# A change to a kernel

A Trainium2 kernel in Tile. Each change is traced through the code before it is run; then its result is given, and at the end why.

## The inputs

From the reference program:

~~~python
D_MODEL = 2048
BATCH = 1
SEQ = 256
DEPTH = 1
RMS_EPS = 1e-6
RWKV_WIDTH = D_MODEL // 2
RWKV_HEAD = 64
RWKV_HEADS = RWKV_WIDTH // RWKV_HEAD
DECAY_RANK = 64
AAA_RANK = 64
GATE_RANK = 160
RWKV_GN_EPS = 64e-5
S5_WIDTH = D_MODEL // 2
S5_GROUP = 16
S5_GROUPS = S5_WIDTH // S5_GROUP
S5_STATE = 64
DT_MIN = 1e-3
DT_MAX = 1e-1
N_GROUPS = 4
EXPERTS_PER_GROUP = 8
N_EXPERTS = N_GROUPS * EXPERTS_PER_GROUP
TOP_K_INNER = 2
D_EXPERT = D_MODEL // 4
RWKV_SPLITS = [RWKV_WIDTH, 2 * RWKV_WIDTH, 3 * RWKV_WIDTH, 3 * RWKV_WIDTH + DECAY_RANK, 3 * RWKV_WIDTH + DECAY_RANK + AAA_RANK]
RWKV_COLS = 3 * RWKV_WIDTH + DECAY_RANK + AAA_RANK + GATE_RANK
IN_SPLITS = [RWKV_COLS, RWKV_COLS + S5_WIDTH, RWKV_COLS + S5_WIDTH + D_MODEL]
IN_COLS = RWKV_COLS + S5_WIDTH + 2 * D_MODEL
kernel_name = "hybrid_rwkv7_s5_hmoe_block"
~~~

The reference program's inputs, by name, type and shape:

~~~text
x: float32 [1, 256, 2048]
norm_mix_g: float32 [1, 2048]
w_in: float32 [1, 2048, 8480]
rwkv_mu: float32 [1, 3360]
rwkv_w0: float32 [1, 1024]
rwkv_w_up: float32 [1, 64, 1024]
rwkv_a0: float32 [1, 1024]
rwkv_a_up: float32 [1, 64, 1024]
rwkv_g_up: float32 [1, 160, 1024]
rwkv_k_k: float32 [1, 1024]
rwkv_k_a: float32 [1, 1024]
rwkv_r_k: float32 [1, 16, 64]
rwkv_ln_w: float32 [1, 1024]
rwkv_ln_b: float32 [1, 1024]
rwkv_w_out: float32 [1, 1024, 2048]
s5_lam_re: float32 [1, 64, 64]
s5_lam_im: float32 [1, 64, 64]
s5_log_step: float32 [1, 64]
s5_b_re: float32 [1, 64, 64, 16]
s5_b_im: float32 [1, 64, 64, 16]
s5_c_re: float32 [1, 64, 16, 64]
s5_c_im: float32 [1, 64, 16, 64]
s5_d: float32 [1, 1024]
s5_w_glu_v: float32 [1, 1024, 2048]
s5_w_glu_g: float32 [1, 1024, 2048]
w_out: float32 [1, 2048, 2048]
norm_ffn_g: float32 [1, 2048]
router_group_w: float32 [1, 2048, 4]
router_group_b: float32 [1, 4]
router_expert_w: float32 [1, 2048, 32]
router_expert_b: float32 [1, 32]
moe_w_gate: float32 [1, 32, 2048, 512]
moe_w_up: float32 [1, 32, 2048, 512]
moe_w_down: float32 [1, 32, 512, 2048]
norm_final_g: float32 [2048]
~~~

## The kernel

This version passes the check below. Parts that the changes do not touch are left out, as marked.

~~~python
import math
from contextlib import ExitStack
import concourse.bass as bass
import concourse.tile as tile
from concourse import mybir
from concourse.masks import make_identity
from concourse._compat import with_exitstack
F32 = mybir.dt.float32
F32R = mybir.dt.float32r
I32 = mybir.dt.int32
AF = mybir.ActivationFunctionType
OP = mybir.AluOpType
AX = mybir.AxisListType
PSUM = bass.MemoryType.PSUM
DRAM = bass.MemoryType.DRAM
T = 256
# ... lines 17 to 23 stand in the diff
MAGIC = 12582912.0
TWO_PI = 2.0 * math.pi
PC = {}
_o = 0
for _n, _w in (("mixg", 16), ("ffng", 16), ("mu", 27), ("w0", 8), ("a0", 8), ("kk", 8), ("ka", 8),
               ("rk", 8), ("lnw", 8), ("lnb", 8), ("sd", 8), ("lre", 32), ("lim", 32), ("lst", 32)):
    PC[_n] = _o
    _o += _w
NPC = _o
class Timeline:
# ... lines 34 to 38 left out
    def place(self, tag, bufs, t):
        r = self.ring.setdefault(tag, [])
        r.append(t.tensor.name)
        if len(r) > bufs:
            old = r.pop(0)
            self.base[r[-1]] = max([0.0] + [e for d in (self.wr, self.rd) for e, _ in d.get(old, {}).values()])
# ... lines 45 to 78 left out
    def emit(self, op):
# ... lines 80 to 82 left out
        if op.fn not in (None, AF.Copy, AF.Identity, AF.Square, AF.Abs, self.table):
# ... lines 84 to 96 left out
    def do(self, op):
        if self.rec is None:
            return self.emit(op)
        self.rec.append(op)
# ... lines 101 to 103 left out
class Paced:
    def __init__(self, eng, kind, tl):
        self._e, self._k, self._tl = eng, kind, tl
    def __getattr__(self, name):
        f = getattr(self._e, name)
        def g(*a, **k):
            aps = [x for x in a if hasattr(x, "tensor")]
            outs = [k[n] for n in ("out", "accum_out") if k.get(n) is not None]
            if "out" not in k:
                outs.append(aps.pop(0))
            ins = aps + [x for n, x in k.items() if n not in ("out", "accum_out") and hasattr(x, "tensor")]
# ... lines 115 to 126 left out
            elif self._k == "act":
                own = 0.1
                c = 0.085 + n * 0.84e-3 + 0.08 * sum(hasattr(k.get(x), "tensor") for x in ("scale", "bias"))
                fn = next((x for x in list(a) + list(k.values()) if isinstance(x, AF)), None)
# ... lines 131 to 138 left out
class Stream:
    def __init__(self, gen, tl, prio=0.0):
        self.gen, self.tl, self.prio, self.q, self.live, self.t = gen, tl, prio, [], True, None
    def head(self):
        while True:
            while self.q and self.q[0].eng is None:
# ... lines 145 to 148 left out
            try:
                d = next(self.gen)
# ... lines 151 to 155 left out
    def run(self):
        n = 1
        while self.q[0].eng == "pe" and n < len(self.q) and self.q[n].eng == "pe":
# ... lines 159 to 161 left out
        if self.t is None:
            self.t = max(self.tl.data(o) for o in self.q[:self.run()])
        return max(self.t, self.tl.clk[self.q[0].eng])
    def go(self):
        for _ in range(self.run()):
            self.tl.emit(self.q.pop(0))
        self.t = None
_BLOCKS = (["u%d" % j for j in range(8)] + ["lora", "xg"] + [c + str(j) for c in "rkv" for j in range(8)] +
# ... lines 170 to 176 stand in the diff
    ar = ctx.enter_context(tc.tile_pool(name="ar", bufs=1))
    psA = ctx.enter_context(ExitStack())
    pm = psA.enter_context(tc.tile_pool(name="pm", bufs=1, space=PSUM))
    sf = psA.enter_context(tc.tile_pool(name="sf", bufs=1))
    sw = psA.enter_context(tc.tile_pool(name="sw", bufs=1))
    pools = [sf]
    dr = ctx.enter_context(tc.tile_pool(name="dr", bufs=1, space=DRAM))
    cnt = [0]
    NA, NB, NW, NX = 18, 3, 2, 4
    live = [0]
# ... lines 187 to 190 left out
    def slot(name, dtype=F32):
# ... lines 192 to 194 left out
        return ar.tile([128, 2048], dtype, tag="a", bufs=NA, name=f"{name}_{cnt[0]}")
    def half(name, dtype=F32):
        cnt[0] += 1
        return ar.tile([128, 1024], dtype, tag="b", bufs=NB + 1, name=f"{name}_{cnt[0]}")
# ... lines 199 to 206 left out
    def stile(shape, tag, bufs=2, dtype=F32):
        cnt[0] += 1
        return pools[0].tile(shape, dtype, tag=tag, bufs=bufs, name=f"{tag}_{cnt[0]}")
# ... lines 210 to 213 left out
    ORDER = (["u0","u1","lora"]+r0[:4]+["u2"]+r0[4:8]+["u3"]+r0[8:]+["u4","xg","w32","u5"]+gb_[:5]+["u6"]+gb_[5:8]+["u7"]+r1+gb_[8:]+blocks("ga",16) + blocks("glu", 16) + blocks("ro", 8))
    for n in ORDER:
        if n == "w32":
            halves.append((win32, 512))
            continue
        w = wglu[int(n[3:])] if n[:3] == "glu" else wro[int(n[2:])] if n[:2] == "ro" else win[_BLOCKS.index(n)]
        halves += [(w[:, 0:1024], 1024), (w[:, 1024:2048], 1024)]
    for n in range(4):
        for kh in range(8):
            halves.append((wout[kh * 256:(kh + 1) * 256, n * 512:(n + 1) * 512].rearrange("(k p) c -> p k c", p=128), 1024))
# ... lines 224 to 234 stand in the diff
            self.t, self.used = {}, []
        def issue(self, upto=10 ** 6, spare=0):
            while self.n < min(upto, len(etiles)) and (self.more or room(1 + spare)):
                x_ = self.more > 0
                if x_:
                    self.more -= 1
# ... lines 241 to 248 stand in the diff
            self.issue(self.pos + 1)
            self.pos += 1
            t, x_ = self.t.pop(self.pos - 1)
            self.used.append(x_)
            return t
        def done(self):
            self.more += sum(self.used)
            free(len(self.used) - sum(self.used))
            self.used = []
            self.issue(spare=self.spare)
    xw = Experts()
    class Halves:
        def __init__(self):
            self.pos = self.nd = self.nh = self.ok = self.used = 0
            self.raw, self.hi, self.lo, self.free = {}, {}, {}, []
        def load(self, upto):
            while self.nd < min(upto, len(halves)):
                src, w = halves[self.nd]
                t = half("wr")
                d = t[:, :w] if len(src.shape) == 2 else t.rearrange("p (k c) -> p k c", k=2)
                nc.sync.dma_start(d, src)
# ... lines 270 to 279 left out
        def split(self, n):
# ... lines 281 to 283 left out
            act.copy(t[:, :w], raw[:, :w])
            self.hi[n] = t
            t, w = self.make(n, "wl")
            dve.tensor_tensor(t[:, :w], raw[:, :w], self.hi[n].bitcast(F32)[:, :w], op=OP.subtract)
            self.lo[n] = t
            self.nh += 1
            def f():
                self.free.append(clk["dve"])
                self.ok += 1
            ctl(f)
        def splits(self):
            while self.nh < len(halves):
                while self.nh > self.used + NW:
# ... lines 297 to 299 left out
        def upto(self, n):
            while self.nh < min(n, len(halves)):
                self.split(self.nh)
        def next(self):
            self.pos += 1
            return self.hi.pop(self.pos - 1), self.lo.pop(self.pos - 1)
# ... lines 306 to 309 left out
    def split(hi, lo, src):
        act.copy(hi, src)
        dve.tensor_tensor(lo, src, hi.bitcast(F32), op=OP.subtract)
    hv = Halves()
    def mm3(ps, w, a, start, stop):
        for i, (x_, y_) in enumerate(((0, 0), (0, 1), (1, 0))):
            pe.matmul(ps, lhsT=w[x_], rhs=a[y_], start=start and i == 0, stop=stop and i == 2)
    xt = [slot("x") for _ in range(2)]
# ... lines 318 to 321 left out
    prm = cp.tile([128, NPC], F32, name="prm")
    nc.gpsimd.dma_start(prm, par)
    def P(n, j=0, w=1):
        return prm[:, PC[n] + j:PC[n] + j + w]
    ident = cp.tile([128, 128], F32, name="ident")
    make_identity(nc, ident)
    jp = half("jp")[:, :128]
    pool.iota(jp, pattern=[[1, 128]], base=0, channel_multiplier=-1, allow_small_or_imprecise_dtypes=True)
    iot = cp.tile([128, T], F32, name="iot")
    pool.iota(iot, pattern=[[1, T]], base=0, channel_multiplier=0, allow_small_or_imprecise_dtypes=True)
# ... lines 332 to 347 stand in the diff
    act.activation(cst[:, 5:6], cst[:, 0:1], AF.Sqrt)
    c_rms, c_gn, c_magic, c_hpi = (cst[:, i:i + 1] for i in range(4))
    def pmm():
        cnt[0] += 1
        return tl.place("mm", 2, pm.tile([128, 512], F32, tag="mm", bufs=2, name=f"mm_{cnt[0]}"))
    def ps5():
        cnt[0] += 1
        return tl.place("s5", 3, pm.tile([128, 512], F32, tag="s5", bufs=3, name=f"s5_{cnt[0]}"))
# ... lines 356 to 358 left out
    hT = [[slot("hT", F32R) for _ in range(2)] for _ in range(2)]
    def hk(k):
        return [t[k // 8][:, (k % 8) * 256:(k % 8 + 1) * 256] for t in hT]
    ps = psd()
    for b in range(4):
        pe.transpose(ps[:8, b * 128:(b + 1) * 128], hsel[:, b], ident)
    dve.tensor_copy(hsel_t.rearrange("p a b -> p (a b)"), ps[:8])
    def rstd(ss, eps_ap, scale):
        r = stile([128, 1], "rs", 4)
# ... lines 368 to 374 stand in the diff
    dve.tensor_scalar(om_ka, P("ka", 0, 8), -1.0, 1.0, op0=OP.mult, op1=OP.add)
    banks = [pmm(), pmm()] + [psd() for _ in range(3)] + [ps5() for _ in range(3)]
    at = lambda k: banks[k // 4 * 2 + k % 2][:, k // 2 % 2 * T:(k // 2 % 2 + 1) * T]
    xs = [slot("sq") for _ in range(2)]
    for i in range(2):
        ss = stile([128, 4], "ss", 2)
        for h in range(2):
            act.activation(xs[i][:, h * 1024:(h + 1) * 1024], xt[i][:, h * 1024:(h + 1) * 1024], AF.Square,
                           accum_out=ss[:, h:h + 1])
            if h == 0:
                dve.tensor_scalar(ss[:, 2:3], ss[:, 0:1], 1.0 / D, RMS_EPS, op0=OP.mult, op1=OP.add)
        r = ss[:, 3:4]
        act.activation(r, ss[:, 1:2], AF.Sqrt, bias=ss[:, 2:3], scale=1.0 / D)
        dve.reciprocal(r, r)
        for g in range(4):
            cs = slice(g * 512, (g + 1) * 512)
            if i and g % 2:
                act.activation(xs[i][:, cs], xt[i][:, cs], AF.Copy, scale=r)
            else:
                dve.tensor_scalar(xs[i][:, cs], xt[i][:, cs], r, None, op0=OP.mult)
        for k in range(16):
            pe.transpose(at(k)[:, i * 128:(i + 1) * 128],
                         xs[i][:, k * 128:(k + 1) * 128], ident)
    for k in range(16):
        if k % 8 == 0:
            hv.upto(k // 8 + 1)
        ps = at(k)
        hi, lo = hk(k)
        act.activation(hi, ps, AF.Copy, scale=P("mixg", k))
        dve.scalar_tensor_tensor(lo, ps, P("mixg", k), hi.bitcast(F32), op0=OP.mult, op1=OP.subtract)
# ... lines 405 to 408 left out
    def evac(f):
        out_[0] += 1
        ctl(lambda: evs.append(f))
    def evacs():
        def f():
            out_[0] -= 1
        while True:
# ... lines 416 to 421 left out
    def finish(*names):
        ctl(lambda: done.update(names))
    def block(acts, ps, ncol=128):
        n, h = len(acts), 8 if ncol == 128 else 16
        for k in range(n):
            if k % h == 0:
                while hv.ok <= hv.pos:
                    yield "wait"
                w = hv.next()
# ... lines 431 to 437 left out
    def s5():
        Cc = slot("Cc")
        nc.gpsimd.dma_start(Cc, sc)
        c = {n: stile([128, 32], "c5" + n, 1) for n in
# ... lines 442 to 449 left out
        dve.tensor_scalar(n_, c["th"], 1.0 / TWO_PI, MAGIC, op0=OP.mult, op1=OP.add)
        dve.tensor_scalar(n_, n_, MAGIC, None, op0=OP.subtract)
        P1, P2, P3 = 6.28125, 0.0019350051879882812, 3.0199159819567e-07
        r_ = c["t1"]
        dve.scalar_tensor_tensor(r_, n_, -P1, c["th"], op0=OP.mult, op1=OP.add)
        dve.scalar_tensor_tensor(r_, n_, -P2, r_, op0=OP.mult, op1=OP.add)
        dve.scalar_tensor_tensor(r_, n_, -P3, r_, op0=OP.mult, op1=OP.add)
# ... lines 457 to 460 left out
        act.activation(c["cs"], c["t2"], AF.Sin, bias=c_hpi, scale=-1.0)
        dve.tensor_mul(c["cs"], c["cs"], c["rho"])
        dve.tensor_scalar(c["cs"], c["cs"], 1.0, None, op0=OP.subtract)
# ... lines 464 to 477 left out
        dve.tensor_scalar(c["f"], r_, 1.0 / TWO_PI, None, op0=OP.mult)
        dve.tensor_scalar(c["fh"], c["f"], MAGIC / 65536, None, op0=OP.add)
        dve.tensor_scalar(c["fh"], c["fh"], MAGIC / 65536, None, op0=OP.subtract)
# ... lines 481 to 487 left out
        krb = c["kr"][:, :, None].to_broadcast([128, 32, 32])
        kib = c["ki"][:, :, None].to_broadcast([128, 32, 32])
# ... lines 490 to 499 left out
        dve.scalar_tensor_tensor(CINv, CINv, -1.0, tv, op0=OP.mult, op1=OP.subtract)
# ... lines 501 to 508 left out
        def tables(q):
            E = ring[:, q % 3 * 512:q % 3 * 512 + 512].rearrange("p (a t) -> p a t", a=2)
            act.activation(E[:, 0], iot, AF.Copy, scale=c["fh"][:, q:q + 1])
            act.activation(E[:, 1], iot, AF.Identity, scale=c["f"][:, q:q + 1], bias=c_magic)
            dve.scalar_tensor_tensor(E[:, 0], E[:, 1], MAGIC, E[:, 0], op0=OP.subtract, op1=OP.subtract)
            dve.scalar_tensor_tensor(E[:, 0], iot, c["fl"][:, q:q + 1], E[:, 0], op0=OP.mult, op1=OP.subtract)
            act.activation(E[:, 1], E[:, 0], AF.Identity, bias=c_magic)
            dve.scalar_tensor_tensor(E[:, 0], E[:, 1], MAGIC, E[:, 0], op0=OP.subtract, op1=OP.subtract)
            act.activation(E[:, 1], E[:, 0], AF.Sin, scale=-TWO_PI)
            act.activation(E[:, 0], E[:, 0], AF.Abs)
            act.activation(E[:, 0], E[:, 0], AF.Sin, bias=c_hpi, scale=-TWO_PI)
# ... lines 520 to 531 left out
        def out_of(q, pA, pB, yp):
            qi = q % 4
            for i, (cv, r) in enumerate(((CRv, pA[:, :T]), (CRv, pB[:, T:]), (CINv, pB[:, :T]), (CINv, pA[:, T:]))):
                pe.matmul(yp[32 * qi:32 * qi + 32, :T], lhsT=cv[:, q], rhs=r, start=(i == 0), stop=(i == 3))
        def skip_of(kb, yp):
            dve.scalar_tensor_tensor(u_of(kb), u_of(kb), P("sd", kb), yp[:, :T], op0=OP.mult, op1=OP.add)
        Es, bus, prods, yps = {}, {}, {}, {}
        at = dict.fromkeys(("tab", "bu", "mul", "prod", "out"), 0)
# ... lines 540 to 543 left out
        def tabs():
            for q in range(32):
                while q > at["prod"] + 2:
# ... lines 547 to 550 left out
        def vec():
            for q in range(32):
                while at["tab"] <= q or at["bu"] <= q or q > at["out"] + 1:
# ... lines 554 to 558 left out
                dve.tensor_mul(V1.rearrange("p (a t) -> p a t", a=2), b3, E[:, 0:1].to_broadcast([128, 2, T]))
                dve.tensor_mul(V2.rearrange("p (a t) -> p a t", a=2), b3, E[:, 1:2].to_broadcast([128, 2, T]))
# ... lines 561 to 563 left out
                rho = c["rho"][:, q:q + 1].to_broadcast([128, T])
                dve.tensor_tensor_scan(V2[:, :T], rho, V1[:, :T], 0.0, op0=OP.mult, op1=OP.add)
                dve.tensor_tensor_scan(V2[:, T:], rho, V1[:, T:], 0.0, op0=OP.mult, op1=OP.add)
                z3 = V2.rearrange("p (a t) -> p a t", a=2)
                dve.tensor_mul(V1.rearrange("p (a t) -> p a t", a=2), z3, E[:, 0:1].to_broadcast([128, 2, T]))
                dve.tensor_mul(V2[:, :T], V2[:, :T], E[:, 1])
                dve.scalar_tensor_tensor(V2[:, T:], V2[:, T:], -1.0, E[:, 1], op0=OP.mult, op1=OP.mult)
# ... lines 571 to 573 left out
        def prod():
            for q in range(34):
                if q < 32:
                    while "u%d" % (q // 4) not in done or q > at["mul"] + 1:
# ... lines 578 to 582 left out
                if p >= 0:
                    while at["prod"] <= p:
# ... lines 585 to 595 left out
            for i in range(2):
                hs = slice(i * 1024, (i + 1) * 1024)
                act.activation(St["u"][:, hs], St["u"][:, hs], AF.Gelu_apprx_tanh)
                yield
            finish("z")
# ... lines 601 to 603 left out
    def s5_part(n):
        while "s5" not in St:
            yield "wait"
        yield from St["s5"][n]
    def need(n=1):
        while not room(n):
            yield "wait"
    def rwkv(hf):
        while "v%d" % (4 * hf + 3) not in done:
            yield "wait"
        while not room(5):
# ... lines 615 to 623 left out
        bcol = lambda b: slice((4 * hf + b) * 128, (4 * hf + b + 1) * 128)
        yield
        yield from need()
        KS = slot("KS")
        k1, k2 = KS[:, :1024], KS[:, 1024:]
        for b in B4:
            act.activation(blk(k1, b), blk(k_, b), AF.Square, scale=col("kk", b))
        yield
        pn = psd()
        for b in B4:
            pe.matmul(pn[:8, :T], lhsT=hsel[:, b], rhs=blk(k1, b), start=(b == 0), stop=(b == 3))
        yield
        nrm = stile([8, T], "nrm", 1)
# ... lines 637 to 641 left out
        yield from need()
# ... lines 643 to 653 left out
            dve.scalar_tensor_tensor(blk(k1, b), blk(k_, b), col("kk", b), pk[:, T:], op0=OP.mult, op1=OP.mult)
# ... lines 655 to 672 left out
        act.activation(PP, IP, AF.Exp, scale=-C0)
        yield
        act.activation(IP, IP, AF.Exp, scale=C0)
        sfac = stile([128, 4], "sfac")
        act.activation(sfac, fac, AF.Exp, scale=-C0)
        act.activation(mid, mid, AF.Exp, scale=C0)
# ... lines 679 to 711 left out
        for i, (src, c) in enumerate(((v_, 0), (v_, 1), (BK[:, :1024], 0), (BK[:, 1024:], 0))):
# ... lines 713 to 734 left out
        def scores(dst, c, which, mk):
            pss = [psd(), psd()]
            for x, (b, ki, a) in enumerate(which):
                for hp in range(2):
                    pr = slice(64 * hp, 64 * hp + 64)
# ... lines 740 to 762 left out
        for bb in range(4):
            pr = slice(32 * bb, 32 * bb + 32)
# ... lines 765 to 798 left out
        for c in range(2):
# ... lines 800 to 805 left out
            R = slot("R")
# ... lines 807 to 821 left out
            for bb in range(4):
                pr = slice(32 * bb, 32 * bb + 32)
# ... lines 824 to 835 left out
            if c == 0:
# ... lines 837 to 842 left out
                for hp in range(2):
                    pr = slice(64 * hp, 64 * hp + 64)
                    dve.tensor_mul(Sb[pr, :, pr], Sp[pr, 0:256].rearrange("p (b i) -> p b i", b=4),
                                   sfac[pr, :, None].to_broadcast([64, 4, 64]))
            yp = psd()
            for b in B4:
                yo = yp[:, 128 * b:128 * b + 128]
                for hp in range(2):
# ... lines 851 to 854 left out
                    pe.matmul(o, lhsT=VT[c][:, hs], rhs=rv(h, 1), start=False, stop=not c,
                              skip_group_check=True)
                if c:
                    pe.matmul(yo, lhsT=Sb[:, b], rhs=ar4[:, 2 * b + c, 1], start=False, stop=True,
                              skip_group_check=True)
# ... lines 860 to 906 left out
    def shift(dst, ps, mcol, M=128):
# ... lines 908 to 913 left out
    def front():
# ... lines 915 to 920 left out
        def put(n, ps):
# ... lines 922 to 928 left out
            elif n[0] == "g":
                i, j = "ab".index(n[1]), int(n[2:])
                act.copy(sgj(i, j), ps[:, :T])
# ... lines 932 to 937 left out
            else:
                ti, (hf, b) = "rkv".index(n[0]), divmod(int(n[1:]), 4)
                t, o = ((St["rk", hf], 0), (St["rk", hf], 1024), (St["vb", hf], 0))[ti]
                shift(t[:, o + b * T:o + (b + 1) * T], ps, 8 * ti + 4 * hf + b)
            finish(n)
# ... lines 943 to 946 left out
        def glu():
            while "z" not in done or not room(2):
                yield "wait"
            z = (slot("zh", F32R), slot("zl", F32R))
            for i in range(2):
                hs = slice(i * 1024, (i + 1) * 1024)
# ... lines 953 to 955 left out
            while not room(2):
# ... lines 957 to 962 left out
            def put(j, pv, pg):
                tg = stile([128, T], "tg")
# ... lines 965 to 967 left out
            for j in range(16):
                while out_[0] > 1:
                    yield "wait"
                pv, pg = pmm(), ps5()
                yield from block(zk, pv)
                yield from block(zk, pg)
                evac(lambda a=(j, pv, pg): put(*a))
            free(2)
        for n in ORDER:
# ... lines 977 to 979 left out
            if need:
                while out_[0] > 1 or not room(len(need)):
# ... lines 982 to 987 left out
            while out_[0] > 1:
                yield "wait"
            ps = pmm()
            yield from block([hk(k) for k in range(16)], ps, 32 if n == "w32" else 128)
# ... lines 992 to 994 left out
        yield from glu()
        while ("y", 1) not in done or not room(2):
            yield "wait"
        Y = (slot("Yh", F32R), slot("Yl", F32R))
        for i in range(2):
            hs = slice(i * 1024, (i + 1) * 1024)
# ... lines 1001 to 1003 left out
        while not room(4):
            yield "wait"
        mh = [[slot("mix", F32R) for _ in range(2)] for _ in range(2)]
        St["mix"] = lambda k: [t[k // 8][:, (k % 8) * T:(k % 8 + 1) * T] for t in mh]
        yk = [[t[:, k * T:(k + 1) * T] for t in Y] for k in range(8)]
        def put_mix(j, ps):
            tg = stile([128, T], "tg")
# ... lines 1011 to 1013 left out
        for j in range(16):
            if j % 2:
                ctl(lambda: xw.issue(min(xw.n + 1, 7)))
            while out_[0] > 1:
                yield "wait"
            ps = pmm() if j % 2 else ps5()
            yield from block(yk, ps)
            evac(lambda j=j, ps=ps: put_mix(j, ps))
        while out_[0]:
# ... lines 1023 to 1030 left out
    while main.live or main.q:
        behind = "at" in St and St["at"]["prod"] < 32 * (clk["dve"] - Z0) / (Z1 - Z0)
        for x_ in s5s:
            x_.prio = B_P if behind else B_S
        first = {}
        for x_ in streams:
            o = x_.head()
            if o is not None:
                t = x_.start()
                p = t - (B_Q * (x_ is not main) if o.eng == "pe" else x_.prio)
                if o.eng not in first or p < first[o.eng][0]:
                    first[o.eng] = (p, t, x_)
        best = min(first.values(), key=lambda b: b[1])[1:] if first else None
        idle = 0 if best else idle + 1
        assert idle < 4, (live[0], out_, hv.ok, hv.pos, hv.used, sorted(map(str, done)))
        if best:
            best[1].go()
    while ws.q:
        tl.emit(ws.q.pop(0))
    mix = St["mix"]
    acc = [slot("acc").rearrange("p (i c) -> p i c", i=2) for _ in range(2)]
    for h in range(2):
        nc.gpsimd.dma_start(acc[h], x.rearrange("(i p) c -> p i c", i=2)[:, :, h * 1024:(h + 1) * 1024])
    def A(i, c, w=512):
        return acc[c // 1024][:, i, c % 1024:c % 1024 + w]
    xn = [[slot("xn", F32R) for _ in range(2)] for _ in range(2)]
    rt = slot("rt")
    rwt = rt[:, :576].rearrange("p (k e) -> p k e", k=16)
    nc.gpsimd.dma_start(rwt, rw)
    rbt = cp.tile([128, 36], F32, name="rbt")
    nc.gpsimd.dma_start(rbt, rb.to_broadcast([128, 36]))
    dve.tensor_mul(rwt, rwt, P("ffng", 0, 16)[:, :, None].to_broadcast([128, 16, 36]))
    ssp = cp.tile([128, 2, 4], F32, name="ssp")
    pl = psd()
    def after(n, pss):
        xT = [rt[:, 576 + 512 * i:1088 + 512 * i] for i in range(2)]
        pts = [None, None]
        for i in range(2):
            a = A(i, n * 512)
            dve.tensor_add(a, a, pss[i])
            act.activation(xT[i], a, AF.Square, accum_out=ssp[:, i, n:n + 1])
# ... lines 1072 to 1074 left out
        for i in range(2):
            pts[i] = psd()
            for j in range(4):
                pe.transpose(pts[i][:, j * 128:(j + 1) * 128], A(i, n * 512 + j * 128, 128), ident)
        yield
        for i in range(2):
            act.copy(xT[i], pts[i])
        yield
        for i in range(2):
            for j in range(4):
                pe.matmul(pl[:, i * 36:(i + 1) * 36], lhsT=xT[i][:, j * 128:(j + 1) * 128], rhs=rwt[:, 4 * n + j],
                          start=(n == 0 and i == 0 and j == 0), stop=(n == 3 and j == 3), skip_group_check=True)
        yield
        for i in range(2):
            cs = slice(n * 512, (n + 1) * 512)
            split(xn[i][0][:, cs], xn[i][1][:, cs], A(i, n * 512))
    prev = iter(())
    for n in range(4):
        pss = [pmm(), pmm()] if n % 2 else [ps5(), ps5()]
        for kh in range(8):
            hv.upto(hv.pos + NW + 1)
            w = hv.next()
            next(prev, None)
            if kh % 3 == 2:
                xw.issue(xw.n + 1)
            for i in range(2):
                for kk in range(2):
                    k = 2 * kh + kk
                    a = [t[:, i * 128:(i + 1) * 128] for t in mix(k)]
                    wk = [t[:, kk * 512:(kk + 1) * 512] for t in w]
                    for x_, y_ in ((0, 0), (0, 1), (1, 0)):
                        pe.matmul(pss[i], lhsT=a[x_], rhs=wk[y_], start=(k == 0 and x_ + y_ == 0),
                                  stop=(k == 15 and x_ == 1))
        prev = after(n, pss)
    for _ in range(4):
        next(prev)
    free(4)
    rr = cp.tile([128, 2, 1], F32, name="rr")
    dve.tensor_reduce(rr, ssp, axis=AX.X, op=OP.add)
    act.activation(rr, rr, AF.Sqrt, bias=c_rms, scale=1.0 / D)
    dve.reciprocal(rr, rr)
    lg = cp.tile([128, 2, 36], F32, name="lg")
    for i in range(2):
        dve.scalar_tensor_tensor(lg[:, i], pl[:, i * 36:(i + 1) * 36], rr[:, i], rbt, op0=OP.mult, op1=OP.add)
    next(prev, None)
# ... lines 1120 to 1125 left out
    pools[0] = psB.enter_context(tc.tile_pool(name="sB", bufs=1))
    def pst(tag, bufs, shape=(128, 512)):
        cnt[0] += 1
        return pq.tile(list(shape), F32, tag=tag, bufs=bufs, name=f"{tag}_{cnt[0]}")
    xw.more = NX
    xw.issue(spare=2)
    onesm = stile([128, 128], "onesm", 1, F32)
    pool.memset(onesm, 1.0)
    R = lambda n, w: stile([128, 2] + list(w), "ro_" + n, 1)
    bc = lambda ap, *w: ap.to_broadcast([128, 2] + list(w))
    def first_max(src, w, nm):
        m = R(nm + "m", [1])
        dve.tensor_reduce(m, src, axis=AX.X, op=OP.max)
        eq = R(nm + "e", [w])
        dve.tensor_tensor(eq, src, bc(m, w), op=OP.is_lt)
        dve.scalar_tensor_tensor(eq, eq, 100.0, bc(iot[:, None, 0:w], w), op0=OP.mult, op1=OP.add)
        ix = R(nm + "i", [1])
        dve.tensor_reduce(ix, eq, axis=AX.X, op=OP.min)
        oh = R(nm + "o", [w])
        dve.tensor_tensor(oh, bc(iot[:, None, 0:w], w), bc(ix, w), op=OP.is_equal)
        return m, oh
# ... lines 1147 to 1156 left out
    dve.tensor_reduce(sel, selp.rearrange("p i g e -> p i e g"), axis=AX.X, op=OP.add)
    m1, oh1 = first_max(sel, 8, "a")
    sel2 = R("sel2", [8])
    dve.scalar_tensor_tensor(sel2, oh1, -1e30, sel, op0=OP.mult, op1=OP.add)
# ... lines 1161 to 1168 left out
    pp = pst("tr", 2)
# ... lines 1170 to 1172 left out
    pos = R("pos", [32])
    dve.scalar_tensor_tensor(pos, pp[:, 0:64].rearrange("p (i e) -> p i e", i=2), 1.0, asg, op0=OP.add, op1=OP.mult)
    dve.tensor_scalar(pos, pos, 1.0, None, op0=OP.subtract)
    gts = R("gts", [32])
    gtr = R("gtr", [32, 2])
    ovd = dr.tile([128, 2, NE], F32, name="ovd")
    def weights():
        gs = R("gs", [1])
        dve.tensor_reduce(gs, ge, axis=AX.X, op=OP.add)
        gp = R("gp", [1])
        dve.reciprocal(gp, gs)
# ... lines 1184 to 1192 left out
        dve.tensor_mul(gts.rearrange("p i (g e) -> p i g e", g=4), bc(oh1[:, :, None, :], 4, 8), g48)
        dve.tensor_copy(gtr[:, :, :, 0], gts)
        dve.tensor_copy(gtr[:, :, :, 1], bc(rr, 32))
        ovf = R("ovf", [32])
        dve.scalar_tensor_tensor(ovf, pos, float(CAP), gts, op0=OP.is_ge, op1=OP.mult)
        ov1 = R("ov1", [32])
        dve.tensor_scalar(ov1, pos, float(CAP), None, op0=OP.is_ge)
        ov2 = stile([128, 1], "ov2", 1)
# ... lines 1201 to 1219 stand in the diff
            for dd in range(2):
                d = 2 * d2 + dd
                for i in range(2):
                    for x_ in range(2):
                        pe.matmul(ps[:, dd * 256:(dd + 1) * 256], lhsT=xn[i][x_][:, d * 128:(d + 1) * 128],
                                  rhs=oh[i].rearrange("p a b -> p (a b)"), start=(i + x_ == 0), stop=(i + x_ == 2))
            for dd in range(2):
                d = 2 * d2 + dd
# ... lines 1228 to 1257 stand in the diff
        act.activation(r, r, AF.Sqrt, bias=c_rms, scale=1.0 / D)
        dve.reciprocal(r, r)
        for h in range(2):
            for i in range(2):
                o = fin["o"][i][:, h * 1024:(h + 1) * 1024]
                if h:
                    dve.scalar_tensor_tensor(o, A(i, 1024, 1024), r[:, i], fin["g"][:, 1024:2048], op0=OP.mult, op1=OP.mult)
# ... lines 1265 to 1316 stand in the diff
            ovn = stile([128, 1], "ovn", 1)
            dve.tensor_scalar(ovn, pov[:, 0:1], 0.0, float(NE), op0=OP.is_gt, op1=OP.mult)
            ovi = stile([128, 1], "ovi", 1, I32)
            dve.tensor_copy(ovi, ovn)
            nov = nc.values_load(ovi[0:1, 0:1], min_val=0, max_val=NE)
        if e == NE - 3:
            xw.spare = 1
        if e == NE - 2:
            xw.spare = 0
            fin["g"], f1 = slot("fg"), half("f1")
            for h in range(2):
                nc.gpsimd.dma_start(f1[32 * h:32 * h + 1], fing[:, h * 1024:(h + 1) * 1024])
        if e == NE - 1:
            for n in range(4):
                ps, h = pst("tr", 2), 32 * (n // 2)
# ... lines 1332 to 1365 stand in the diff
        if e:
            down(e - 1, hT_)
# ... lines 1368 to 1376 stand in the diff
    with tc.If(nov > 0):
        h2 = [slot("h2") for _ in range(2)]
        dg = half("dg")[:, :256].rearrange("p (i t) -> p i t", i=2)
        for i in range(2):
            dve.tensor_scalar(dg[:, i], ident, rr[:, i], None, op0=OP.mult)
        for d in range(16):
            ps = pst("tr", 2)
            for i in range(2):
                for x_ in range(2):
                    pe.matmul(ps[:, i * 128:(i + 1) * 128], lhsT=xn[i][x_].bitcast(F32)[:, d * 128:(d + 1) * 128],
                              rhs=dg[:, i], start=(x_ == 0), stop=(x_ == 1))
            act.activation(h2[d // 8][:, (d % 8) * 256:(d % 8 + 1) * 256], ps[:, :256], AF.Copy, scale=P("ffng", d))
        free(4)
    with tc.For_i(0, nov, 1) as ev:
        gt = stile([128, 2], "ogt", 1)
        nc.sync.dma_start(gt[:, :, None], ovd[:, :, bass.ds(ev, 1)])
        hid = slot("ohid")
# ... lines 1394 to 1403 stand in the diff
            hf_ = hid[:, f * 256:(f + 1) * 256]
            act.activation(hf_, pgu[:, 0:256], AF.Silu)
            dve.tensor_mul(hf_, hf_, pgu[:, 256:512])
        wd = [slot("owd") for _ in range(4)]
        for f in range(4):
# ... lines 1409 to 1415 stand in the diff
                a = A(i, n * 512)
# ... lines 1417 to 1424 stand in the diff
    f = {k: np.asarray(v) for k, v in inputs.items()}
    win = f["w_in"][0].reshape(16, 128, 8480)
    r0, k0, v0, lo, xg, u0, ga, gb = 0, 1024, 2048, 3072, 3200, 3360, 4384, 6432
    starts = [u0 + 128 * j for j in range(8)] + [lo, xg]
    for base, n in ((r0, 8), (k0, 8), (v0, 8), (ga, 16), (gb, 16)):
        starts += [base + 128 * j for j in range(n)]
    W1 = np.empty((66, 128, 16, 128), np.float32)
    for i, s in enumerate(starts):
        W1[i] = win[:, :, s:s + 128].transpose(1, 0, 2)
    w32 = win[:, :, 3328:3360].transpose(1, 0, 2).reshape(128, 512)
    col = lambda a: a.reshape(-1, 128).T
    mu = f["rwkv_mu"][0]
    mucols = np.zeros((128, 27), np.float32)
    mucols[:, :26] = mu[:3328].reshape(26, 128).T
    mucols[:32, 26] = mu[3328:]
    stc = lambda a: a.reshape(32, 128).T
    lst = np.repeat(f["s5_log_step"][0][:, None], 64, axis=1)
    par = np.concatenate([col(f["norm_mix_g"][0]), col(f["norm_ffn_g"][0]), mucols,
                          col(f["rwkv_w0"][0]), col(f["rwkv_a0"][0]), col(f["rwkv_k_k"][0]),
                          col(f["rwkv_k_a"][0]), col(f["rwkv_r_k"][0].reshape(-1)), col(f["rwkv_ln_w"][0]),
                          col(f["rwkv_ln_b"][0]), col(f["s5_d"][0]), stc(f["s5_lam_re"][0]),
                          stc(f["s5_lam_im"][0]), stc(lst)], axis=1)
    lora = np.concatenate([f["rwkv_w_up"][0], f["rwkv_a_up"][0]], axis=0)
    sb = np.zeros((4, 2, 16, 8, 2, 2, 64), np.float32)
    scm = np.zeros((2, 64, 2, 32, 2, 16), np.float32)
    for a, (bn, cn) in enumerate((("s5_b_re", "s5_c_re"), ("s5_b_im", "s5_c_im"))):
        b_ = f[bn][0].reshape(8, 4, 2, 64, 16)
        c_ = f[cn][0].reshape(32, 2, 16, 64)
        for gl in range(2):
            sb[:, gl, :, :, a, gl, :] = b_[:, :, gl].transpose(1, 3, 0, 2)
            scm[gl, :, a, :, gl, :] = c_[:, gl].transpose(2, 0, 1)
    gl_ = np.stack([f["s5_w_glu_v"][0], f["s5_w_glu_g"][0]])
    wglu = gl_.reshape(2, 8, 128, 16, 128).transpose(3, 2, 0, 1, 4).reshape(16, 128, 2048)
# ... lines 1458 to 1467 stand in the diff
    import concourse.bacc as _bacc
    import concourse.tile as _tile
    from concourse import mybir as _mybir
    from concourse.bass_utils import run_bass_kernel_spmd as _run
    nc = _bacc.Bacc("TRN2", target_bir_lowering=False, num_devices=1)
    arrays, args = {}, {}
    for name, a in _lay_out(inputs).items():
# ... lines 1475 to 1482 left out
    return r.results[0]["out_0_dram"].reshape(1, T, D)
~~~

## The check

Each version is built for the chip and then run in the instruction-level simulator with its race detector on. The run must end, and the outputs must be finite and agree with the reference within bounds. A version can fail by a data race, a semaphore race, a deadlock, NaN or inf, wrong values, a read of memory that it has not written, or a refusal by the build. The simulator fills memory that was never written with NaN and refuses most reads of bytes that still belong to an earlier tile. Tile gives a tile its slot at its first write; tiles of one tag take their slots in the order in which the code first writes them, while other ready work may be reordered; a deadlock over slots is found when the kernel is built.

## Change 1, to the kernel above

~~~diff
--- before.py
+++ after.py
@@ -17,7 +17,7 @@
 D = 2048
 W = 1024
 NE = 32
-CAP = 64
+CAP = 32
 RMS_EPS = 1e-6
 GN_EPS = 64e-5
 C0 = math.exp(-0.5)
@@ -170,7 +170,7 @@
            ["ga%d" % j for j in range(16)] + ["gb%d" % j for j in range(16)])
 @with_exitstack
 def hybrid_block(ctx: ExitStack, tc: tile.TileContext, x, win, win32, par, lora, gup, sb, sc, wglu, wro, wout,
-                 rw, rb, mg, mu_, md, fing, out):
+                 rw, rb, mgu, md, fing, out):
     nc = tc.nc
     ctx.enter_context(tc.manual_schedule())
     cp = ctx.enter_context(tc.tile_pool(name="cp", bufs=1))
@@ -224,11 +224,9 @@
     etiles = []
     for e in range(NE + 1):
         if e < NE:
-            for kg in range(4):
-                for src in (mg, mu_):
-                    etiles.append(src[e, kg * 512:(kg + 1) * 512, :])
+            etiles += [mgu[e, t] for t in range(8)]
         if e:
-            etiles += [md[e - 1, :, t * 512:(t + 1) * 512] for t in range(4)]
+            etiles += [md[e - 1, k * 128:(k + 1) * 128, :] for k in range(4)]
     class Experts:
         def __init__(self):
             self.n = self.pos = self.spare = self.more = 0
@@ -241,8 +239,7 @@
                     t = pools[0].tile([128, 2048], F32, tag="wx", bufs=NX, name=f"wx{self.n}")
                 else:
                     t = slot("wt")
-                nc.sync.dma_start(t.rearrange("p (k c) -> p k c", k=4),
-                                  etiles[self.n].rearrange("(k p) c -> p k c", p=128))
+                nc.sync.dma_start(t, etiles[self.n])
                 self.t[self.n] = (t, x_)
                 self.n += 1
         def next(self):
@@ -332,16 +329,16 @@
     mask = cp.tile([128, 2, 128], F32, name="mask")
     dve.tensor_scalar(mask[:, 0], jp, 0.0, None, op0=OP.is_gt)
     dve.tensor_scalar(mask[:, 1], jp, 0.0, None, op0=OP.is_ge)
-    bones = cp.tile([128, 128], F32, name="bones")
+    bones = sf.tile([128, 128], F32, name="bones")
     dve.memset(bones, 0.0)
     dve.memset(bones[:64, :64], 1.0)
     dve.memset(bones[64:, 64:], 1.0)
-    hsel = cp.tile([128, 4, 8], F32, name="hsel")
+    hsel = sf.tile([128, 4, 8], F32, name="hsel")
     dve.memset(hsel, 0.0)
     for b in range(4):
         for h in range(2):
             dve.memset(hsel[64 * h:64 * h + 64, b, 2 * b + h:2 * b + h + 1], 1.0)
-    hsel_t = cp.tile([8, 4, 128], F32, name="hsel_t")
+    hsel_t = sf.tile([8, 4, 128], F32, name="hsel_t")
     cst = cp.tile([128, 8], F32, name="cst")
     for i, v in enumerate((RMS_EPS, GN_EPS, MAGIC, math.pi / 2, 1.0)):
         dve.memset(cst[:, i:i + 1], v)
@@ -368,7 +365,7 @@
         act.activation(r, ss, AF.Sqrt, bias=eps_ap, scale=scale)
         dve.reciprocal(r, r)
         return r
-    dvd = cp.tile([128, 64], F32, name="dvd")
+    dvd = sf.tile([128, 64], F32, name="dvd")
     om_mu = dvd[:, 0:27]
     dve.tensor_scalar(om_mu, P("mu", 0, 27), -1.0, 1.0, op0=OP.mult, op1=OP.add)
     om_ka = dvd[:, 32:40]
@@ -1201,19 +1198,19 @@
         dve.tensor_reduce(ov2, ov1, axis=AX.XY, op=OP.max)
         pool.dma_start(ovd, ovf)
         return ov2
-    G4 = {}
+    G8, S4 = {}, {}
+    identr = stile([128, 128], "identr", 1, F32R)
+    act.copy(identr, ident)
     def gather(b):
         while not room(2):
             yield
         xw.spare = 0
         xg = [slot("xg") for _ in range(2)]
-        oh = [stile([128, 4, CAP], "oh%d" % i, 1, F32R) for i in range(2)]
-        ogT = half("ogT", F32R).rearrange("p (e t) -> p e t", e=4)
-        gs = stile([128, 4, 2], "gs")
+        oh = [stile([128, 8, CAP], "oh%d" % i, 1, F32R) for i in range(2)]
         for i in range(2):
-            pb = pos[:, i, 4 * b:4 * b + 4][:, :, None].to_broadcast([128, 4, CAP])
-            dve.tensor_tensor(oh[i], iot[:, None, 0:CAP].to_broadcast([128, 4, CAP]), pb, op=OP.is_equal)
-        G4[b] = (xg, ogT, gs)
+            pb = pos[:, i, 8 * b:8 * b + 8][:, :, None].to_broadcast([128, 8, CAP])
+            dve.tensor_tensor(oh[i], iot[:, None, 0:CAP].to_broadcast([128, 8, CAP]), pb, op=OP.is_equal)
+        G8[b] = xg
         yield
         for d2 in range(8):
             ps = pst("tr", 2)
@@ -1228,30 +1225,36 @@
                 act.activation(xg[d // 8][:, (d % 8) * 256:(d % 8 + 1) * 256], ps[:, dd * 256:(dd + 1) * 256],
                                AF.Copy, scale=P("ffng", d))
             yield
+    def spread(q):
+        oh = [stile([128, 4, 4, CAP], "ohr%d" % i, 1, F32R) for i in range(2)]
+        for i in range(2):
+            pb = pos[:, i, 4 * q:4 * q + 4][:, :, None, None].to_broadcast([128, 4, 4, CAP])
+            dve.tensor_tensor(oh[i], iot[:, None, None, 0:CAP].to_broadcast([128, 4, 4, CAP]), pb, op=OP.is_equal)
+        yield
+        lt = lambda e, i: oh[i][:, e].rearrange("p a b -> p (a b)")
+        gs = stile([128, 4, 2], "gs", 3)
+        ot = half("ogT", F32R).rearrange("p (e t) -> p e t", e=4)
+        S4[q] = gs, ot
         ps = pst("tr", 2)
         for e in range(4):
-            for hh in range(2):
-                for i in range(2):
-                    pe.matmul(ps[64 * hh:64 * hh + 64, 2 * e:2 * e + 2], lhsT=oh[i].bitcast(F32)[:, e],
-                              rhs=gtr[:, i, 4 * b + e], start=(i == 0 and e == 0), stop=(i == 1),
-                              skip_group_check=True)
+            for i in range(2):
+                pe.matmul(ps[:, 2 * e:2 * e + 2], lhsT=lt(e, i).bitcast(F32), rhs=gtr[:, i, 4 * q + e],
+                          start=(i == 0 and e == 0), stop=(i == 1), skip_group_check=True)
         dve.tensor_copy(gs.rearrange("p e x -> p (e x)"), ps[:, 0:8])
         yield
         for e in range(4):
             ps = pst("tr", 2)
             for i in range(2):
-                pe.transpose(ps[:CAP, i * 128:(i + 1) * 128], oh[i].bitcast(F32)[:, e], ident)
-            for hh in range(2):
-                act.copy(ogT[64 * hh:64 * hh + 64, e], ps[:CAP, :T])
-            yield
-    ssf = cp.tile([128, 2, 4], F32, name="ssf")
+                pe.matmul(ps[:, i * 128:(i + 1) * 128], lhsT=lt(e, i), rhs=identr, start=True, stop=True)
+            act.copy(ot[:, e], ps[:, :T])
+            yield
+    ssf = cp.tile([128, 2, 2], F32, name="ssf")
     fin = {}
-    def finish(t):
-        for i in range(2):
-            a = A(i, t * 512)
-            act.activation(fin["sq"][:, i * 512:(i + 1) * 512], a, AF.Square, accum_out=ssf[:, i, t:t + 1])
-            if t < 2:
-                dve.tensor_mul(fin["o"][i][:, t * 512:(t + 1) * 512], a, fin["g"][:, t * 512:(t + 1) * 512])
+    def finish(i, h):
+        a = A(i, h * 1024, 1024)
+        act.activation(fin["sq"], a, AF.Square, accum_out=ssf[:, i, h:h + 1])
+        if h == 0:
+            dve.tensor_mul(fin["o"][i][:, 0:1024], a, fin["g"][:, 0:1024])
     def store():
         r = stile([128, 2, 1], "rl")
         dve.tensor_reduce(r, ssf, axis=AX.X, op=OP.add)
@@ -1265,52 +1268,56 @@
                 else:
                     act.activation(o, o, AF.Copy, scale=r[:, i])
                 nc.sync.dma_start(out[i * 128:(i + 1) * 128, h * 1024:(h + 1) * 1024], o)
-    def scatter(e, t, ys):
-        ogT = G4[e // 4][1]
-        ps = [pst("sc", 3) for _ in range(2)]
-        for i in range(2):
-            for x_ in range(2):
-                for hh in range(2):
-                    pr = slice(64 * hh, 64 * hh + 64)
-                    pe.matmul(ps[hh][:, i * 256:(i + 1) * 256], lhsT=ogT[pr, e % 4, i * 128:(i + 1) * 128],
-                              rhs=ys[pr, x_ * 256:(x_ + 1) * 256], start=(x_ == 0), stop=(x_ == 1))
-        for hh in range(2):
-            c = t % 2 * 512 + hh * 256
-            a = acc[t // 2][:, :, c:c + 256]
-            dve.tensor_add(a, a, ps[hh].rearrange("p (i c) -> p i c", i=2))
+    def scatter(e, i, ys):
+        ps = pst("sc", 1, (128, 2048))
+        for x_ in range(2):
+            for c in range(4):
+                pr = slice(32 * c, 32 * c + 32)
+                pe.matmul(ps[:, c * 512:(c + 1) * 512], lhsT=S4[e // 4][1][pr, e % 4, i * 128:(i + 1) * 128],
+                          rhs=ys[pr, x_ * 512:(x_ + 1) * 512], start=(x_ == 0), stop=(x_ == 1))
+        for h in range(2):
+            a = A(i, h * 1024, 1024)
+            dve.tensor_add(a, a, ps[:, h * 1024:(h + 1) * 1024])
+        if i == 0:
+            todo.append((scatter, e, 1, ys))
         if e == NE - 1:
-            todo.append((finish, t))
+            for h in range(2):
+                finish(i, h)
     def down(e, hT_):
-        g = G4[e // 4][2][:, e % 4, 0:1]
-        for t in range(4):
+        g = S4[e // 4][0][:, e % 4, 0:1]
+        yp = pst("y", 1)
+        for k in range(4):
             wd = xw.next()
-            yp = pst("y", 2)
-            for k in range(4):
-                lt = hT_[:, (k % 2) * 128 + (k // 2) * 64:(k % 2) * 128 + (k // 2) * 64 + 64]
-                for hh in range(2):
-                    pe.matmul(yp[64 * hh:64 * hh + 64, 0:256], lhsT=lt,
-                              rhs=wd[:, k * 512 + hh * 256:k * 512 + (hh + 1) * 256],
-                              start=(k == 0), stop=(k == 3), skip_group_check=True)
+            lt = hT_[:, (k % 2) * 64 + (k // 2) * 32:(k % 2) * 64 + (k // 2) * 32 + 32]
+            for c in range(4):
+                pe.matmul(yp[32 * c:32 * c + 32, :], lhsT=lt, rhs=wd[:, c * 512:(c + 1) * 512],
+                          start=(k == 0), stop=(k == 3), skip_group_check=True)
             xw.done()
-            ys = half("ys", F32R)
-            act.activation(ys[:, 0:256], yp[:, 0:256], AF.Copy, scale=g)
-            dve.scalar_tensor_tensor(ys[:, 256:512], yp[:, 0:256], g, ys.bitcast(F32)[:, 0:256], op0=OP.mult,
-                                     op1=OP.subtract)
             back()
-            todo.append((scatter, e, t, ys))
+        ys = half("ys", F32R)
+        act.activation(ys[:, 0:512], yp, AF.Copy, scale=g)
+        dve.scalar_tensor_tensor(ys[:, 512:1024], yp, g, ys.bitcast(F32)[:, 0:512], op0=OP.mult, op1=OP.subtract)
+        todo.append((scatter, e, 0, ys))
     todo = []
     def back():
         fs, todo[:] = todo[::-1], []
         for f, *a in fs:
             f(*a)
+    def beside(b):
+        yield from spread(2 * b + 1)
+        while at_e[0] % 8 < 4:
+            yield
+        if b < 3:
+            xw.spare = 2
+            yield from gather(b + 1)
+            yield from spread(2 * b + 2)
     gq = gather(0)
     next(gq)
     ov2 = weights()
     hd_, hT_ = None, None
+    at_e = [0]
     for e in range(NE + 1):
-        if e % 4 == 1 and e // 4 + 1 < NE // 4:
-            xw.spare = 2
-            gq = gather(e // 4 + 1)
+        at_e[0] = e
         if e == 10:
             pov = pst("tr", 2)
             pe.matmul(pov[:, 0:1], lhsT=onesm, rhs=ov2, start=True, stop=True)
@@ -1332,34 +1339,38 @@
                 pe.matmul(ps, lhsT=onesm[h:h + 1], rhs=f1[h:h + 1, n % 2 * 512:(n % 2 + 1) * 512], start=True, stop=True)
                 act.copy(fin["g"][:, n * 512:(n + 1) * 512], ps)
         if e < NE:
-            xg, _, gs = G4[e // 4]
-            lh = lambda k: xg[k // 8][:, (k % 8) * 256 + (e % 4) * 64:(k % 8) * 256 + (e % 4) * 64 + 64]
+            xg = G8[e // 8]
+            lh = lambda k: xg[k // 8][:, (k % 8) * 256 + (e % 8) * 32:(k % 8) * 256 + (e % 8) * 32 + 32]
             gu = pst("gu", 1)
-            for kg in range(4):
+            for kt in range(8):
                 if e == 0:
                     next(gq)
-                    next(gq)
-                wg_, wu_ = xw.next(), xw.next()
-                for kk in range(4):
-                    k = 4 * kg + kk
-                    for ti, wt in enumerate((wg_, wu_)):
-                        for hh in range(2):
-                            pe.matmul(gu[64 * hh:64 * hh + 64, ti * 256:(ti + 1) * 256], lhsT=lh(k),
-                                      rhs=wt[:, kk * 512 + hh * 256:kk * 512 + (hh + 1) * 256],
-                                      start=(k == 0 and ti == 0), stop=(k == 15), skip_group_check=True)
-                    if kk % 2 and e:
-                        next(gq, None)
+                w = xw.next()
+                for kk in range(2):
+                    for c in range(4):
+                        pe.matmul(gu[32 * c:32 * c + 32, 0:256], lhsT=lh(2 * kt + kk),
+                                  rhs=w[:, kk * 1024 + c * 256:kk * 1024 + (c + 1) * 256],
+                                  start=(kt + kk == 0), stop=(kt == 7 and kk == 1), skip_group_check=True)
+                if kt % 2 and e:
+                    next(gq, None)
                 xw.done()
                 back()
-            if e % 4 in (0, 3):
+            if e == 0:
                 for _ in gq:
                     pass
-            if e % 4 == 3:
+                for _ in spread(0):
+                    pass
+                gq = beside(0)
+            if e % 8 == 7:
+                for _ in gq:
+                    pass
+                gq = beside(e // 8 + 1) if e < NE - 1 else iter(())
                 free(2)
             hd = stile([128, 256], "hd", 1)
-            r = gs[:, e % 4, 1:2]
-            act.activation(hd, gu[:, 0:256], AF.Silu, scale=r)
-            dve.scalar_tensor_tensor(hd, gu[:, 256:512], r, hd, op0=OP.mult, op1=OP.mult)
+            hi_ = slice(64, 128)
+            r = S4[e // 4][0][:, e % 4, 1:2]
+            act.activation(hd[hi_], gu[0:64, 0:256], AF.Silu, scale=r[0:64])
+            dve.scalar_tensor_tensor(hd[hi_], gu[hi_, 0:256], r[hi_], hd[hi_], op0=OP.mult, op1=OP.mult)
         else:
             act.activation(ovn, c_rms, AF.Sqrt)
             fin["sq"], fin["o"] = half("sq"), [slot("o") for _ in range(2)]
@@ -1368,9 +1379,9 @@
         if e < NE:
             hps = pst("tr", 2)
             for j in range(2):
-                pe.transpose(hps[:, j * 128:(j + 1) * 128], hd[:, j * 128:(j + 1) * 128], ident)
-            hT_ = stile([128, 256], "hT_", 1)
-            act.copy(hT_, hps[:, 0:256])
+                pe.transpose(hps[:, j * 64:(j + 1) * 64], hd[hi_, j * 128:(j + 1) * 128], ident[hi_, 64:128])
+            hT_ = stile([128, 128], "hT_", 1)
+            act.copy(hT_, hps[:, 0:128])
     while todo:
         back()
     store()
@@ -1394,10 +1405,12 @@
         wts = [slot("owt") for _ in range(4)]
         for f in range(4):
             pgu = pst("gu", 1)
-            for ti, src in enumerate((mg, mu_)):
+            for ti in range(2):
                 wt = wts[(2 * f + ti) % 4]
-                nc.sync.dma_start(wt.rearrange("p (k c) -> p k c", k=16),
-                                  src[bass.ds(ev, 1)].rearrange("e (k p) c -> p (e k) c", p=128)[:, :, f * 128:(f + 1) * 128])
+                for t in range(8):
+                    nc.sync.dma_start(wt[:, t * 256:(t + 1) * 256].rearrange("p (k c) -> p k c", k=2),
+                                      mgu[bass.ds(ev, 1), t].rearrange("e p (k c) -> p (e k) c", k=2)
+                                      [:, :, ti * 512 + f * 128:ti * 512 + (f + 1) * 128])
                 for k in range(16):
                     pe.matmul(pgu[:, ti * 256:(ti + 1) * 256], lhsT=wt[:, k * 128:(k + 1) * 128],
                               rhs=h2[k // 8][:, (k % 8) * 256:(k % 8 + 1) * 256], start=(k == 0), stop=(k == 15))
@@ -1409,7 +1422,7 @@
             nc.sync.dma_start(wd[f], md[bass.ds(ev, 1)].rearrange("e (f p) c -> p (e f) c", p=128)[:, f, :])
         for i in range(2):
             for n in range(4):
-                ps = pst("sc", 3)
+                ps = pst("tr", 2)
                 for f in range(4):
                     pe.matmul(ps, lhsT=hid[:, f * 256 + i * 128:f * 256 + i * 128 + 128],
                               rhs=wd[f][:, n * 512:(n + 1) * 512], start=(f == 0), stop=(f == 3))
@@ -1417,8 +1430,9 @@
                 dve.scalar_tensor_tensor(a, ps, gt[:, i:i + 1], a, op0=OP.mult, op1=OP.add)
         free(9)
     with tc.If(nov > 0):
-        for t in range(4):
-            finish(t)
+        for i in range(2):
+            for h in range(2):
+                finish(i, h)
         store()
 def _lay_out(inputs):
     import numpy as np
@@ -1458,10 +1472,11 @@
     wro = f["rwkv_w_out"][0].reshape(8, 128, 8, 2, 128).transpose(2, 1, 3, 0, 4).reshape(8, 128, 2048)
     rwm = np.concatenate([f["router_group_w"][0], f["router_expert_w"][0]], axis=1)
     rbm = np.concatenate([f["router_group_b"][0], f["router_expert_b"][0]])[None]
+    mgu = np.stack([f["moe_w_gate"][0], f["moe_w_up"][0]], axis=2)
+    mgu = mgu.reshape(32, 8, 2, 128, 2, 512).transpose(0, 1, 3, 2, 4, 5)
     return dict(x=f["x"][0], win=W1.reshape(66, 128, 2048), win32=w32, par=par, lora=lora, gup=f["rwkv_g_up"][0],
                 sb=sb.reshape(128, 2048), sc=scm.reshape(128, 2048), wglu=wglu, wro=wro, wout=f["w_out"][0],
-                rw=rwm.reshape(16, 128, 36).transpose(1, 0, 2), rb=rbm, mg=f["moe_w_gate"][0], mu_=f["moe_w_up"][0],
-                md=f["moe_w_down"][0], fing=f["norm_final_g"][None])
+                rw=rwm.reshape(16, 128, 36).transpose(1, 0, 2), rb=rbm, mgu=mgu.reshape(32, 8, 128, 2048), md=f["moe_w_down"][0], fing=f["norm_final_g"][None])
 _OUTS = [((T, D), "float32")]
 def kernel(**inputs):
     import numpy as _np
~~~

### Trace

1. Hunks in order.
- CAP goes from 64 to 32.
- The arguments `mg, mu_` become `mgu`.
- `etiles` holds 8 `mgu` tiles and 4 `md` row tiles per expert, each loaded by a plain `[128, 2048]` DMA.
- `bones`, `hsel`, `hsel_t` and `dvd` move from `cp` to `sf`.
- `gather` serves 8 experts. The new `spread(q)` serves 4 with tags "ohr0/1" and "gs" (3) and an "ogT" from `half`; `identr` is new.
- `finish(i, h)` and `ssf` change shape. `scatter` uses one 4-bank "sc" tile, and `down` one "y" tile.
- `beside` paces the generators. The expert loop packs 4 column tiles. `hd` lives in partitions 64 to 127.
- The overflow loop and the host layout follow.

2. Weight layout. `np.stack(..., axis=2)` gives (32, 2048, 2, 512). The reshape to (32, 8, 2, 128, 2, 512) and transpose (0,1,3,2,4,5) put column kk*1024 + ti*512 + c in tile t, partition p. Contraction row is (2t+kk)*128+p. The loop reads `w[:, kk * 1024 + c * 256:...]` with `lh(2 * kt + kk)`, so c=0,1 are the gate halves and c=2,3 the up halves. Row groups 0-63 of `gu` hold gate, 64-127 up. These agree. The dict order `rb, mgu, md, fing` matches the signature.

3. Do the four starts in `gu` clear one another? Each c starts at `kt + kk == 0` and writes partitions 32c to 32c+31, one quadrant each. The PSUM page of the Trainium skill says the `first_mm` clear covers the bank times the written quadrants, so the four groups are independent. The same holds for `yp[32 * c:32 * c + 32, :]`, 512 fp32, one bank.

4. Activation. `act.activation(hd[hi_], gu[0:64, 0:256], AF.Silu, scale=r[0:64])` reads at 0 and writes at 64, and the scale lies on the input's partitions. The replaced code also wrote partitions 64 up from an input at 0. The next DVE op has `gu[hi_]`, `r[hi_]` and `hd[hi_]` all at 64, with only one PSUM tensor. The lower half of `hd` is never written, so is it read? The transposes take `hd[hi_, ...]` with `ident[hi_, 64:128]`, a 64x64 identity, so it is not.

5. `hT_` column is j*64 + half*32 + s, for hidden index half*256 + j*128 + p. `down` takes `(k % 2) * 64 + (k // 2) * 32`. For k=0, 1, 3 that is 0, 64, 96, meaning hidden 0, 128, 384. `md` tile k starts at row 128k. Correct.

6. `spread`. `oh[i]` is [128, 4, 4, 32], and `lt(e, i)` is [128, 128] with the one-hot repeated four times. In the `gs` matmuls only e=0, i=0 starts. Later columns find clear bits and overwrite, and i=1 adds. `gtr` is written by `weights()` before the loop, and `spread(0)` runs at the end of e=0's weight loop. `ot[32c+s, e, t]` is the one-hot transposed by `identr`, which `act.copy(identr, ident)` fills first. Values 0 and 1 survive F32R.

7. `scatter`: row tile c writes bank c of `ps`, for both x_. Could different row tiles share a bank, which raises a collision? `ps[:, c * 512:(c + 1) * 512]` is exactly one bank per c, so they do not. Start and stop are per bank. `ys` partition 32c+s holds output columns c*512 on, matching the bank. The adds read 1024 columns, two banks; the skill's advanced page allows one instruction to read several banks. `A(i, h * 1024, 1024)` is `acc[h][:, i, 0:1024]`. Banks in all: gu 1, tr 2, y 1, sc 4, which is 8.

8. Generator timing. At e=0, one `next(gq)` per kt produces d=2kt and 2kt+1 just before their use; 8 yields serve 8 calls. Then `spread(0)` is drained. `beside(0)` runs `spread(1)`, 6 yields, at 4 per expert: over during e=2, before e=4 needs `S4[1]`. From e=4, `gather(1)` has 9 yields and `spread(2)` 6, and the rest is drained at e=7, where `at_e[0] % 8` is 7 and the pause loop cannot spin. At e=24 `beside(3)` makes `spread(7)` and stops at b=3. At e=31 `iter(())` follows. All of `S4[0..7]` and `G8[0..3]` exist in time.

9. Can `while not room(2)` spin in the drain at e=7? From e=4 `xw.spare = 2`, so `done` keeps two slots back. Of 18 slots, acc 2, xn 4 and xg 2 leave 10 for weights, plus 4 "wx". Two completions of "a" tiles give the room, within about six `done` calls, well before e=7. At e=29 spare=1 keeps one for "fg". At e=31 the two xg are freed for the two "o". No spin.

10. Tag "b", 4 slots. Live at once: at e=1, ogT0, ogT1, ys0. `scatter(e, 1)` runs at iteration e+2, kt=1, before ys(e+1) is first written by the end of that iteration. ogT0 is last read at e=5, kt=1; ogT2 comes at about e=6 or 7. At the end come ogT7, sq and ys31, with f1 read at e=31. Never above four. A strict ring would break this, but the replaced code kept one ogT live across sixteen ys, so free slots are taken. "gs" 3 is enough: gs0 is last read in iteration 4. "ohr" 1 is rewritten only after the previous `spread` has issued all its reads.

11. Moved constants: the `bones`, `hsel`, `hsel_t` and `dvd` uses shown are in the first phase. Whether an omitted line of the second phase uses them is not shown; the purpose, masks and head selectors, belongs to `rwkv` and `shift`.

12. Space. The second phase gains ohr 4096 and identr 512 and a third gs of 32 bytes, and loses 512 of `hT_` and 2944 from `cp`: about +1184 bytes. Known large parts are 18*8192 + 4*4096 + 4*8192 = 196608 of about 212,800, and the small tiles are partly omitted. The total cannot be formed, and it may be tight. This stays open.

13. End and overflow. `scatter(31, i)` calls `finish(i, h)` after its adds; `ssf[:, i, h]` is filled for all four before `store`. With CAP 32, expert loads average 16 if 512 assignments spread, so an overflow is possible; its path writes slot t*256 of `wt` from `mgu` with k=2t+kk, which is read as `wt[:, k * 128:...]`. The "tr" tile replaces "sc". All 16 k are filled.

14. Weighing. Layout, quadrants, banks, slot counts and pacing all close. The riskiest new access is the four-row-tile scatter, closed by `ps[:, c * 512:(c + 1) * 512]` giving each row tile its own bank. The remaining doubt is SBUF space in the second phase, which would be a build refusal. The forecast is a pass.

Verdict before the run: it passes the check (chance of passing: 77 in 100).

### Result

The version passed the check.

## Why change 1 passed

A near version deadlocked:

~~~text
DeadlockException: Deadlock detected!
Tile gs_855_10340 (needed by I-10351, InstTensorCopy from kernel.py::137) is waiting for a slot of tag 'gs' of pool 'sB' (bufs=2); all of that tag's slots are held by gs_709_9209, gs_814_10066.
Tile wt_871_10447 (needed by I-10448, InstDMACopy from kernel.py::242) is waiting for a slot of tag 'a' of pool 'ar' (bufs=18); all of that tag's slots are held by acc_588_8151, acc_589_8152, wt_842_10259, wt_843_10265, wt_848_10284, wt_852_10309, wt_854_10330, wt_858_10352, wt_859_10362, wt_864_10416, wt_865_10422, wt_866_10428, xg_766_9650, xg_767_9651, xn_590_8155, xn_591_8156, xn_592_8157, xn_593_8158.
[cut]
~~~

From that version to this one:

~~~diff
--- before.py
+++ after.py
@@ -1233,5 +1233,5 @@
         yield
         lt = lambda e, i: oh[i][:, e].rearrange("p a b -> p (a b)")
-        gs = stile([128, 4, 2], "gs")
+        gs = stile([128, 4, 2], "gs", 3)
         ot = half("ogT", F32R).rearrange("p (e t) -> p e t", e=4)
         S4[q] = gs, ot
~~~

The tightest place is the lifetime of the "gs" tiles, and `gs = stile([128, 4, 2], "gs", 3)` keeps it right.

`spread(1)` and `spread(2)` have written their `gs` by the end of e=7. In e=8 the new `beside` generator is called at kt=1, which gives the one-hots. At kt=3 it issues `dve.tensor_copy(gs.rearrange(...), ...)` for `spread(3)`. The last reader of the tile from `spread(1)` is `down(7, hT_)`, issued only after the kt loop of e=8, through `S4[e // 4][0]`. Three `gs` tiles are therefore live at once.

With the default two buffers, the third write waits for a release that depends on a later `down`. The near version's message shows this: an `InstTensorCopy` needs `gs_855_10340` while `gs_709_9209` and `gs_814_10066` hold both slots. These are likely the tiles of `spread(3)`, `spread(1)` and `spread(2)`. The stalled `wt_871_10447` is likely a consequence, since weights behind the blocked work are not released.

With three buffers, `spread(4)` writes no earlier than e=14, after the tiles of `spread(1)` and `spread(2)` have had their last reads. The slot rule comes from the task's check and the message; the lifetimes come from the code.

On a chip. No chip run of this version is shown, and a pass in the simulator leaves that open.

The trace in hindsight. Step 10 decided the "gs" count, but only partly. Its reason, "gs0 is last read in iteration 4", is true yet concerns an easy generation. The binding one is the `gs` of `spread(1)`, read at the end of e=8 after the third tile's write at kt=3. The trace never set that pair side by side.

Recounted and holding: eight PSUM banks, six yields of `spread`, +1184 bytes apart from the smaller `ssf`, and ten "a" slots for weights, which the message's list also shows.

Steps 11 and 12 rested on left-out lines; the pass settles that the moved constants and the SBUF space are accepted. Step 10's remark on a strict ring inferred the builder's behaviour from the replaced code.

To carry over. When a generator that fills per-group tiles is paced ahead of its consumer, count the live tiles of each tag at the group boundary, where the last group's final reader is issued after the next-but-one group's first write. Check every generation, not only the first.
